# A change to a kernel

A Trainium2 kernel in Tile. Each change is traced through the code before it is run; then its result is given, and at the end why.

## The reference

~~~python
import numpy as np
def setup_inputs():
    batch, n_heads, seq, head_dim = 8, 12, 1024, 64
    return {
        "attn_weights": np.random.randn(batch, n_heads, seq, seq).astype(np.float32),
        "v": np.random.randn(batch, n_heads, seq, head_dim).astype(np.float32),
    }
def reference(attn_weights: np.ndarray, v: np.ndarray) -> np.ndarray:
    return np.einsum('bhqs,bhsd->bhqd', attn_weights, v).astype(np.float32)
import numpy as _np_drawn
_drawn = setup_inputs
def setup_inputs():
    _np_drawn.random.seed(5946337)
    return _drawn()
~~~

## The kernel

This version passes the check below.

~~~python
from contextlib import ExitStack
import concourse.bass as bass
import concourse.tile as tile
from concourse import bass_utils, mybir
from concourse.bass import ds, ts
from concourse._compat import with_exitstack
@with_exitstack
def kernel_body(
    ctx: ExitStack,
    tc: tile.TileContext,
    attn_weights: bass.AP,
    v: bass.AP,
    out: bass.AP,
):
    nc = tc.nc
    fp32 = mybir.dt.float32
    bf16 = mybir.dt.bfloat16
    B, H, Q, S = attn_weights.shape
    D = v.shape[-1]
    NH = B * H
    NP = NH // 2
    P = 128
    HP = P // 2
    G = Q // HP
    GH = G // 2
    KW = S // (2 * P)
    SB = S // P
    VH = 4
    VP = P // VH
    VB = S // VP // SB
    NV = NH // VH
    LH = 6
    LAST = [(0, 3), (3, 3), (6, 3), (9, 3)]
    DIRECT = [(12, 2), (14, 1), (15, 1)]
    chunks_of = {NP - 2: [(0, GH), (GH, GH)], NP - 1: LAST + DIRECT}
    attn_p = attn_weights.rearrange("b (hp two) (p g) s -> (b hp) (two p) (g s)", two=2, p=HP, g=G)
    out_p = out.rearrange("b (hp two) (p g) d -> (b hp) (two p) g d", two=2, p=HP, g=G)
    v_g = v.rearrange("b (hq four) (p r) d -> (b hq) (four p) (r d)", four=VH, p=VP)
    const_pool = ctx.enter_context(tc.tile_pool(name="const", bufs=1))
    abf_pool = ctx.enter_context(tc.tile_pool(name="abf", bufs=3))
    at_pool = ctx.enter_context(tc.tile_pool(name="at", bufs=2))
    vr_pool = ctx.enter_context(tc.tile_pool(name="vr", bufs=2))
    vbf_pool = ctx.enter_context(tc.tile_pool(name="vbf", bufs=4))
    ot_pool = ctx.enter_context(tc.tile_pool(name="ot", bufs=2))
    o_pool = ctx.enter_context(tc.tile_pool(name="op", bufs=3))
    pt_pool = ctx.enter_context(tc.tile_pool(name="pt", bufs=4, space=bass.MemoryType.PSUM))
    po_pool = ctx.enter_context(tc.tile_pool(name="po", bufs=2, space=bass.MemoryType.PSUM))
    px_pool = ctx.enter_context(tc.tile_pool(name="px", bufs=2, space=bass.MemoryType.PSUM))
    ident = const_pool.tile([P, P], fp32)
    spread = const_pool.tile([P, VB, P], bf16)
    def constants():
        nc.vector.memset(ident, 0.0)
        nc.gpsimd.affine_select(
            out=ident,
            in_=ident,
            compare_op=mybir.AluOpType.not_equal,
            fill=1.0,
            base=0,
            pattern=[[-1, P]],
            channel_multiplier=1,
        )
        nc.vector.memset(spread, 0.0)
        for h in range(VH):
            nc.gpsimd.affine_select(
                out=spread[ds(h * VP, VP)],
                in_=spread[ds(h * VP, VP)],
                compare_op=mybir.AluOpType.not_equal,
                fill=1.0,
                base=0,
                pattern=[[1, VB], [-1, P]],
                channel_multiplier=VB,
            )
    abf_of = {}
    vr_of = {}
    vbf_of = {}
    def load_attn(ip):
        abf = abf_pool.tile([P, G, S], bf16)
        abf_of[ip] = abf
        for g0, gn in chunks_of.get(ip, [(0, G)]):
            nc.gpsimd.dma_start(
                out=abf[:, ds(g0, gn)].rearrange("p g s -> p (g s)"),
                in_=attn_p[ip][:, ds(g0 * S, gn * S)],
            )
    def load_first_v():
        v32 = const_pool.tile([P, VB, SB * D], fp32)
        nc.sync.dma_start(out=v32.rearrange("p b x -> p (b x)"), in_=v_g[0])
        vr = vr_pool.tile([P, VB, SB * D], bf16)
        vr_of[0] = vr
        nc.vector.tensor_copy(out=vr, in_=v32)
    def load_v(iv):
        vr = vr_pool.tile([P, VB, SB * D], bf16)
        vr_of[iv] = vr
        nc.gpsimd.dma_start(out=vr.rearrange("p b x -> p (b x)"), in_=v_g[iv])
    def spread_v(iv):
        vr = vr_of.pop(iv)
        for h in range(VH):
            if h % 2 == 0:
                vbf = vbf_pool.tile([P, SB, 2, D], bf16)
                vbf_of[VH // 2 * iv + h // 2] = vbf
            px = px_pool.tile([P, SB * D], fp32)
            rows = ds(h * VP, VP)
            for b in range(VB):
                nc.tensor.matmul(
                    out=px,
                    lhsT=spread[rows, b],
                    rhs=vr[rows, b],
                    start=(b == 0),
                    stop=(b == VB - 1),
                )
            copy = nc.vector.tensor_copy if h % 2 == 0 else nc.scalar.copy
            copy(out=vbf[:, :, h % 2], in_=px.rearrange("p (k d) -> p k d", k=SB))
    def transpose_g(abf, at, g):
        pt = pt_pool.tile([P, KW, P], fp32)
        words = abf[:, g].bitcast(fp32).rearrange("p (c k) -> p k c", k=KW)
        for k in range(KW):
            nc.tensor.matmul(
                out=pt[:, k],
                lhsT=words[:, k],
                rhs=ident,
                is_transpose=True,
                start=(k == 0),
                stop=(k == KW - 1),
            )
        copy = nc.vector.tensor_copy if g % 2 == 0 else nc.scalar.copy
        copy(
            out=at[:, g].rearrange("c k j two -> c (k j two)"),
            in_=pt.rearrange("c k j -> c (k j)").bitcast(bf16),
        )
    def multiply(at, vbf, po, h, half, j0, g0, gn):
        n = 0
        for kw in range(KW):
            for par in range(2):
                nc.tensor.matmul(
                    out=po[h][ds(half * D, D), ds(j0 * HP, gn * HP)],
                    lhsT=vbf[:, 2 * kw + par, h],
                    rhs=at[:, ds(g0, gn), kw, ds(h * HP, HP), par],
                    start=(n == 0),
                    stop=(n == SB - 1),
                )
                n += 1
    def to_sbuf(po, ot, j0, jn):
        for h in range(2):
            copy = nc.vector.tensor_copy if h == 0 else nc.scalar.copy
            copy(
                out=ot[:, ds(j0, jn), h],
                in_=po[h][:, ds(j0 * HP, jn * HP)].rearrange("p (j q) -> p j q", j=jn),
            )
    def transpose_back(ot, o_halves, j0, jn):
        px = px_pool.tile([P, jn, P], fp32)
        for j in range(jn):
            nc.tensor.matmul(
                out=px[:, j],
                lhsT=ot[:, j0 + j].rearrange("p h q -> p (h q)"),
                rhs=ident,
                is_transpose=True,
                start=(j == 0),
                stop=(j == jn - 1),
            )
        nc.scalar.copy(
            out=o_halves[:, :, ds(j0, jn)].rearrange("p half j d -> p j half d"),
            in_=px.rearrange("p j (half d) -> p j half d", half=2),
        )
    def pair(ip):
        abf = abf_of.pop(ip)
        at = at_pool.tile([P, G, KW, P, 2], bf16)
        vbf = vbf_of.pop(ip)
        po = [po_pool.tile([P, GH * HP], fp32, name="po") for h in range(2)]
        ot = ot_pool.tile([P, GH, 2, HP], fp32)
        osb = o_pool.tile([P, G, D], fp32)
        o_halves = osb.rearrange("p (half j) d -> p half j d", half=2)
        halves = ip in chunks_of
        for half in range(2):
            for g in range(half * GH, (half + 1) * GH):
                transpose_g(abf, at, g)
            if halves:
                for h in range(2):
                    multiply(at, vbf, po, h, half, 0, half * GH, GH)
        load_ahead(ip)
        if not halves:
            for h in range(2):
                for half in range(2):
                    multiply(at, vbf, po, h, half, 0, half * GH, GH)
        to_sbuf(po, ot, 0, GH)
        if ip % 2 == 0 and ip // 2 + 1 < NV:
            spread_v(ip // 2 + 1)
        for j0 in (0, 4):
            transpose_back(ot, o_halves, j0, 4)
        nc.sync.dma_start(
            out=out_p[ip].rearrange("p g d -> p (g d)"),
            in_=osb.rearrange("p g d -> p (g d)"),
        )
    def last_pair(ip):
        abf = abf_of.pop(ip)
        at = at_pool.tile([P, G, KW, P, 2], bf16)
        vbf = vbf_of.pop(ip)
        po = [po_pool.tile([P, GH * HP], fp32, name="po") for h in range(2)]
        ot = ot_pool.tile([P, GH, 2, HP], fp32)
        osb = o_pool.tile([P, G, D], fp32)
        o_halves = osb[:, : 2 * LH].rearrange("p (half j) d -> p half j d", half=2)
        out_halves = out_p[ip][:, : 2 * LH].rearrange("p (half j) d -> p half j d", half=2)
        for g0, gn in LAST:
            for g in range(g0, g0 + gn):
                transpose_g(abf, at, g)
            half, j0 = divmod(g0, LH)
            for h in range(2):
                multiply(at, vbf, po, h, half, j0, g0, gn)
            if half:
                to_sbuf(po, ot, j0, gn)
                transpose_back(ot, o_halves, j0, gn)
                nc.sync.dma_start(
                    out=out_halves[:, :, ds(j0, gn)], in_=o_halves[:, :, ds(j0, gn)]
                )
        for g0, gn in DIRECT:
            px = px_pool.tile([P, gn, 2, D], fp32)
            for g in range(g0, g0 + gn):
                transpose_g(abf, at, g)
            for g in range(g0, g0 + gn):
                n = 0
                for kw in range(KW):
                    for par in range(2):
                        nc.tensor.matmul(
                            out=px[:, g - g0].rearrange("p h d -> p (h d)"),
                            lhsT=at[:, g, kw, :, par],
                            rhs=vbf[:, 2 * kw + par].rearrange("p h d -> p (h d)"),
                            start=(n == 0),
                            stop=(n == SB - 1),
                        )
                        n += 1
            for h in range(2):
                copy = nc.vector.tensor_copy if h == 0 else nc.scalar.copy
                rows = ds(h * HP, HP)
                copy(out=osb[rows, ds(g0, gn)], in_=px[rows, :, h])
            if g0 != 14:
                first = min(g0, 14)
                n = g0 + gn - first
                nc.sync.dma_start(out=out_p[ip][:, ds(first, n)], in_=osb[:, ds(first, n)])
    def load_ahead(ip):
        nxt = ip + 3
        if nxt < NP:
            if nxt % 2 == 1 and (nxt + 1) // 2 < NV:
                load_v((nxt + 1) // 2)
            load_attn(nxt)
    load_attn(0)
    load_first_v()
    constants()
    load_v(1)
    load_attn(1)
    load_attn(2)
    spread_v(0)
    for ip in range(NP - 1):
        pair(ip)
    last_pair(NP - 1)
_INS = ['attn_weights', 'v']
_OUTS = [((8, 12, 1024, 64), 'float32')]
def kernel(**inputs):
    import numpy as _np
    import concourse.bacc as _bacc
    import concourse.tile as _tile
    from concourse import mybir as _mybir
    from concourse.bass_utils import run_bass_kernel_spmd as _run
    nc = _bacc.Bacc("TRN2", target_bir_lowering=False, num_devices=1)
    arrays, args = {}, []
    for name in _INS:
        a = _np.ascontiguousarray(inputs[name])
        if a.dtype.kind in "iu":
            a = a.astype(_np.int64)
        arrays[f"in_{name}_dram"] = a
        args.append(nc.dram_tensor(f"in_{name}_dram", a.shape, _mybir.dt.from_np(a.dtype), kind="ExternalInput").ap())
    for i, (shape, dtype) in enumerate(_OUTS):
        dt = _mybir.dt.from_np(_np.dtype(dtype))
        args.append(nc.dram_tensor(f"out_{i}_dram", shape, dt, kind="ExternalOutput").ap())
    with _tile.TileContext(nc) as tc:
        kernel_body(tc, *args)
    r = _run(nc, [arrays], core_ids=[0])
    got = tuple(r.results[0][f"out_{i}_dram"] for i in range(len(_OUTS)))
    return got[0]
~~~

## The check

Each version is built for the chip and then run in the instruction-level simulator with its race detector on. The run must end, and the outputs must be finite and agree with the reference within bounds. A version can fail by a data race, a semaphore race, a deadlock, NaN or inf, wrong values, a read of memory that it has not written, or a refusal by the build. The simulator fills memory that was never written with NaN and refuses most reads of bytes that still belong to an earlier tile. Tile gives a tile its slot at its first write; tiles of one tag take their slots in the order in which the code first writes them, while other ready work may be reordered; a deadlock over slots is found when the kernel is built. The race detector takes semaphore waits and drains, with what follows from them, as order. Queue order serves between TensorE's matmuls and transposes, except in the row-tile case below; on another engine it does not order a compute instruction's write after an earlier compute instruction's read, whatever the distance. It also counts as data races, when nothing orders them, two engines on one PSUM bank and 32-partition quadrant, reads included; two matmuls from different row tiles of one tiling mode into one bank and quadrant; and two Pool instructions in which different Q7 cores both read or both write the same 16 partitions, the cores being counted from each operand's start partition. A wait on an engine's compute instruction covers its earlier compute instructions. Most reads of SBUF or PSUM bytes last written under another tensor's name are refused, padding included.

## Change 1, to the kernel above

~~~diff
--- before.py
+++ after.py
@@ -15,6 +15,7 @@
     nc = tc.nc
     fp32 = mybir.dt.float32
     bf16 = mybir.dt.bfloat16
+    PE = mybir.EngineType.PE
     B, H, Q, S = attn_weights.shape
     D = v.shape[-1]
     NH = B * H
@@ -29,28 +30,317 @@
     VP = P // VH
     VB = S // VP // SB
     NV = NH // VH
-    LH = 6
-    LAST = [(0, 3), (3, 3), (6, 3), (9, 3)]
-    DIRECT = [(12, 2), (14, 1), (15, 1)]
-    chunks_of = {NP - 2: [(0, GH), (GH, GH)], NP - 1: LAST + DIRECT}
+    DIRECT = NP - 3
+    LOOPED = DIRECT - 1
+    HELD = 9
+    NO = HELD + 3
+    pieces_of = {
+        NP - 4: [(0, GH), (GH, GH)],
+        NP - 3: [(0, GH), (GH, GH)],
+        NP - 2: [(0, 4), (4, 4), (8, 4), (12, 4)],
+        NP - 1: [(0, 4), (4, 4), (8, 4), (12, 2), (14, 1), (15, 1)],
+    }
+    groups_of = {p: [(0, 4), (4, 4), (8, 4), (12, 4)] for p in range(DIRECT, NP - 1)}
+    groups_of[NP - 1] = [(0, 4), (4, 4), (8, 4), (12, 2), (14, 2)]
+    last_stores = {4: (0, 8), 8: (8, 4), 12: (12, 2), 14: (14, 2)}
     attn_p = attn_weights.rearrange("b (hp two) (p g) s -> (b hp) (two p) (g s)", two=2, p=HP, g=G)
     out_p = out.rearrange("b (hp two) (p g) d -> (b hp) (two p) g d", two=2, p=HP, g=G)
     v_g = v.rearrange("b (hq four) (p r) d -> (b hq) (four p) (r d)", four=VH, p=VP)
-    const_pool = ctx.enter_context(tc.tile_pool(name="const", bufs=1))
-    abf_pool = ctx.enter_context(tc.tile_pool(name="abf", bufs=3))
-    at_pool = ctx.enter_context(tc.tile_pool(name="at", bufs=2))
-    vr_pool = ctx.enter_context(tc.tile_pool(name="vr", bufs=2))
-    vbf_pool = ctx.enter_context(tc.tile_pool(name="vbf", bufs=4))
-    ot_pool = ctx.enter_context(tc.tile_pool(name="ot", bufs=2))
-    o_pool = ctx.enter_context(tc.tile_pool(name="op", bufs=3))
-    pt_pool = ctx.enter_context(tc.tile_pool(name="pt", bufs=4, space=bass.MemoryType.PSUM))
-    po_pool = ctx.enter_context(tc.tile_pool(name="po", bufs=2, space=bass.MemoryType.PSUM))
-    px_pool = ctx.enter_context(tc.tile_pool(name="px", bufs=2, space=bass.MemoryType.PSUM))
-    ident = const_pool.tile([P, P], fp32)
-    spread = const_pool.tile([P, VB, P], bf16)
-    def constants():
-        nc.vector.memset(ident, 0.0)
-        nc.gpsimd.affine_select(
+    def on_dve(g):
+        return g % 8 in (0, 2, 4, 5, 7)
+    def sem(name):
+        return tc.alloc_semaphore(name)
+    def count_of(g):
+        return sum(on_dve(x) == on_dve(g) for x in range(g + 1))
+    PER_DVE = sum(on_dve(g) for g in range(G))
+    PER_ACT = G - PER_DVE
+    with tc.tile_critical(no_gpsimd_drain=True):
+        sb = lambda name, shape, dt: nc.alloc_sbuf_tensor(name, shape, dt).ap()
+        ident = sb("ident", [P, P], fp32)
+        spread = sb("spread", [P, VB, P], bf16)
+        abf = [sb(f"abf{i}", [P, G, S], bf16) for i in range(2)]
+        at = sb("at", [P, G, KW, P, 2], bf16)
+        v32 = sb("v32", [P, VB, SB * D], fp32)
+        vr = sb("vr", [P, VB, SB * D], bf16)
+        vr_last = sb("vr_last", [P, VB, SB * D], bf16)
+        vbf = [sb(f"vbf{i}", [P, SB, 2, D], bf16) for i in range(2)]
+        ot = sb("ot", [P, GH, 2, HP], fp32)
+        osb = [sb(f"osb{i}", [P, G, D], fp32) for i in range(NO)]
+        bank = [nc.alloc_psum_tensor(f"bank{i}", [P, 512], fp32).ap() for i in range(8)]
+        pt = [b.rearrange("p (k j) -> p k j", k=KW) for b in bank[:4]]
+        po = bank[4:6]
+        px = bank[6:8]
+        s_abf = [sem(f"s_abf{i}") for i in range(2)]
+        s_piece = {(p, n): sem(f"s_piece{p}_{n}") for p in pieces_of for n in range(len(pieces_of[p]))}
+        s_v0, s_v, s_vlast = sem("s_v0"), sem("s_v"), sem("s_vlast")
+        s_osb = [sem(f"s_osb{i}") for i in range(NO)]
+        s_end = sem("s_end")
+        s_t = {True: sem("s_t_dve"), False: sem("s_t_act")}
+        s_sp = [sem("s_sp_dve"), sem("s_sp_act")]
+        s_m = [sem("s_m_dve"), sem("s_m_act")]
+        s_back, s_x = sem("s_back"), sem("s_x")
+        s_cp = [[sem(f"s_cp{i}_{g}") for g in range(G - 4)] for i in range(2)]
+        s_vbf = [[sem(f"s_vbf{i}_{h}") for h in range(2)] for i in range(2)]
+        s_ot = [[sem(f"s_ot{i}_{h}") for h in range(2)] for i in range(2)]
+        s_c = {True: sem("s_c_dve"), False: sem("s_c_act")}
+        s_out, s_od, s_oa = sem("s_out"), sem("s_od"), sem("s_oa")
+        s_memset, s_const, s_vcast = sem("s_memset"), sem("s_const"), sem("s_vcast")
+        def vr_of(p):
+            return vr_last if p // 2 == NV - 1 else vr
+        pe = nc.tensor
+        def transpose_g(a, g):
+            words = a[:, g].bitcast(fp32).rearrange("p (c k) -> p k c", k=KW)
+            for k in range(KW):
+                last = pe.matmul(
+                    out=pt[g % 4][:, k],
+                    lhsT=words[:, k],
+                    rhs=ident,
+                    is_transpose=True,
+                    start=(k == 0),
+                    stop=(k == KW - 1),
+                )
+            last.then_inc(s_t[on_dve(g)])
+        def spread_v(i, source):
+            for h in range(2):
+                rows = ds((2 * i + h) * VP, VP)
+                for b in range(VB):
+                    last = pe.matmul(
+                        out=po[h],
+                        lhsT=spread[rows, b],
+                        rhs=source[rows, b],
+                        start=(b == 0),
+                        stop=(b == VB - 1),
+                    )
+                last.then_inc(s_sp[h])
+        def transpose_back():
+            for n in range(2):
+                for j in range(4):
+                    last = pe.matmul(
+                        out=px[n][:, ds(j * P, P)],
+                        lhsT=ot[:, 4 * n + j].rearrange("p h q -> p (h q)"),
+                        rhs=ident,
+                        is_transpose=True,
+                        start=(j == 0),
+                        stop=(j == 3),
+                    )
+                last.then_inc(s_back)
+        def multiply(i):
+            for h in range(2):
+                for half in range(2):
+                    n = 0
+                    for kw in range(KW):
+                        for par in range(2):
+                            last = pe.matmul(
+                                out=po[h][ds(half * D, D)],
+                                lhsT=vbf[i][:, 2 * kw + par, h],
+                                rhs=at[:, ds(half * GH, GH), kw, ds(h * HP, HP), par],
+                                start=(n == 0),
+                                stop=(n == SB - 1),
+                            )
+                            n += 1
+                last.then_inc(s_m[h])
+        def pe_pair(i, n, before, waits, wait_v, first=False):
+            for g in range(G):
+                if g in waits:
+                    pe.wait_ge(*waits[g])
+                if g >= 4:
+                    pe.wait_ge(s_cp[i][g - 4], n)
+                transpose_g(abf[i], g)
+            if not first:
+                for h in range(2):
+                    pe.wait_ge(s_ot[1 - i][h], before)
+            if wait_v is not None:
+                pe.wait_ge(*wait_v)
+            spread_v(i, vr)
+            if not first:
+                transpose_back()
+            for h in range(2):
+                pe.wait_ge(s_vbf[i][h], n)
+            multiply(i)
+        def pe_direct(p):
+            i = p % 2
+            starts = {g0: n for n, (g0, gn) in enumerate(pieces_of[p])}
+            ends = {g0 + gn - 1: g0 for g0, gn in groups_of[p]}
+            base = (p - DIRECT) * len(groups_of[DIRECT])
+            def mul(g):
+                k = [n for n, (g0, gn) in enumerate(groups_of[p]) if g0 <= g < g0 + gn][0]
+                g0, gn = groups_of[p][k]
+                x = px[(base + k) % 2].rearrange("p (g e) -> p g e", g=4)
+                if g == g0 and base + k >= 2:
+                    pe.wait_ge(s_od, base + k - 1)
+                    pe.wait_ge(s_oa, base + k - 1)
+                if p == DIRECT and g == 0:
+                    pe.wait_ge(s_out, p)
+                if g == 0:
+                    for h in range(2):
+                        pe.wait_ge(s_vbf[i][h], p // 2 + 1)
+                copied = (p - DIRECT) * (PER_DVE if on_dve(g) else PER_ACT) + count_of(g)
+                pe.wait_ge(s_c[on_dve(g)], copied)
+                n = 0
+                for kw in range(KW):
+                    for par in range(2):
+                        last = pe.matmul(
+                            out=x[:, g - g0],
+                            lhsT=at[:, g, kw, :, par],
+                            rhs=vbf[i][:, 2 * kw + par].rearrange("p h d -> p (h d)"),
+                            start=(n == 0),
+                            stop=(n == SB - 1),
+                        )
+                        n += 1
+                if g == g0 + gn - 1:
+                    last.then_inc(s_x)
+            done = 0
+            for g in range(G):
+                if g in starts:
+                    if g % 4 == 0:
+                        while done < g:
+                            mul(done)
+                            done += 1
+                    pe.wait_ge(s_piece[p, starts[g]], 16)
+                if p > DIRECT or g >= 4:
+                    q, x = (p, g - 4) if g >= 4 else (p - 1, g + G - 4)
+                    copied = (q - DIRECT) * (PER_DVE if on_dve(x) else PER_ACT) + count_of(x)
+                    pe.wait_ge(s_c[on_dve(x)], copied)
+                transpose_g(abf[i], g)
+                if g == 3:
+                    if p == DIRECT:
+                        for h in range(2):
+                            pe.wait_ge(s_ot[1 - i][h], (p - 1) // 2 + 1)
+                    elif p == NP - 2:
+                        pe.wait_ge(s_vlast, 16)
+                    spread_v(i, vr_of(p))
+                    if p == DIRECT:
+                        transpose_back()
+                if g - done >= 2 and g >= 3:
+                    mul(done)
+                    done += 1
+            while done < G:
+                mul(done)
+                done += 1
+        def piece_waits(p):
+            return {g0: (s_piece[p, n], 16) for n, (g0, gn) in enumerate(pieces_of[p])}
+        pe.wait_ge(s_const, 1 + VH)
+        pe_pair(0, 1, 0, {0: (s_abf[0], 16)}, (s_vcast, 1), first=True)
+        pe_pair(1, 1, 1, {0: (s_abf[1], 16)}, None)
+        with nc.Fori(1, LOOPED // 2, 1, engines=(PE,)) as it:
+            n = pe.snap(it + 1)
+            loaded = pe.snap(it * 16)
+            twice = pe.snap(loaded + 16)
+            pe_pair(0, n, it, {0: (s_abf[0], twice)}, (s_v, loaded))
+            pe_pair(1, n, n, {0: (s_abf[1], twice)}, None)
+        for p in range(LOOPED, DIRECT):
+            wait_v = (s_v, 16 * (p // 2)) if p % 2 == 0 else None
+            pe_pair(p % 2, p // 2 + 1, (p - 1) // 2 + 1, piece_waits(p), wait_v)
+        for p in range(DIRECT, NP):
+            pe_direct(p)
+        def copies_of_pair(p, dve):
+            eng = nc.vector if dve else nc.scalar
+            copy = nc.vector.tensor_copy if dve else nc.scalar.copy
+            per = PER_DVE if dve else PER_ACT
+            h = 0 if dve else 1
+            i = p % 2
+            def spread_copy():
+                eng.wait_ge(s_sp[h], p + 1)
+                copy(
+                    out=vbf[i][:, :, h], in_=po[h].rearrange("p (k d) -> p k d", k=SB)
+                ).then_inc(s_vbf[i][h])
+            def out_copy(n):
+                g0, gn = groups_of[p][n]
+                k = (p - DIRECT) * len(groups_of[DIRECT]) + n
+                eng.wait_ge(s_x, k + 1)
+                if n == 0:
+                    free_osb(eng, p)
+                rows = ds(h * HP, HP)
+                x = px[k % 2].rearrange("p (g e) -> p g e", g=4)
+                copy(
+                    out=osb[p % NO][rows, ds(g0, gn)], in_=x[rows, ds(0, gn), ds(h * D, D)]
+                ).then_inc(s_od if dve else s_oa)
+            direct = p >= DIRECT
+            groups = groups_of[p] if direct else []
+            given = 0
+            for g in range(G):
+                while direct and given < len(groups) and sum(groups[given]) <= (g if g % 4 == 0 else g - 2):
+                    out_copy(given)
+                    given += 1
+                if on_dve(g) == dve:
+                    eng.wait_ge(s_t[dve], p * per + count_of(g))
+                    ins = copy(
+                        out=at[:, g].rearrange("c k j two -> c (k j two)"),
+                        in_=bank[g % 4].bitcast(bf16),
+                    )
+                    if direct:
+                        ins.then_inc(s_c[dve])
+                    elif g < G - 4:
+                        ins.then_inc(s_cp[i][g])
+                if direct and g == 3:
+                    spread_copy()
+                    if p == DIRECT and not dve:
+                        back_copies(p - 1)
+            if not direct:
+                spread_copy()
+            while given < len(groups):
+                out_copy(given)
+                given += 1
+        def free_osb(eng, p):
+            if p >= NO:
+                eng.wait_ge(s_osb[p % NO], 16 * (p // NO))
+        def back_copies(p):
+            halves = osb[p % NO].rearrange("p (half j) d -> p half j d", half=2)
+            free_osb(nc.scalar, p)
+            for n in range(2):
+                nc.scalar.wait_ge(s_back, 2 * p + n + 1)
+                last = nc.scalar.copy(
+                    out=halves[:, :, ds(4 * n, 4)].rearrange("p half j d -> p j half d"),
+                    in_=px[n].rearrange("p (j half d) -> p j half d", half=2, d=D),
+                )
+            last.then_inc(s_out)
+        def ot_copy(p, h):
+            eng = nc.vector if h == 0 else nc.scalar
+            copy = nc.vector.tensor_copy if h == 0 else nc.scalar.copy
+            eng.wait_ge(s_m[h], p + 1)
+            copy(
+                out=ot[:, :, h], in_=po[h].rearrange("p (j q) -> p j q", j=GH)
+            ).then_inc(s_ot[p % 2][h])
+        nc.vector.memset(ident, 0.0).then_inc(s_memset)
+        nc.vector.memset(spread, 0.0).then_inc(s_memset)
+        nc.vector.wait_ge(s_v0, 16)
+        nc.vector.tensor_copy(out=vr, in_=v32).then_inc(s_vcast)
+        for p in range(NP):
+            copies_of_pair(p, True)
+            if p < DIRECT:
+                ot_copy(p, 0)
+        for p in range(NP):
+            copies_of_pair(p, False)
+            if 0 < p < DIRECT:
+                back_copies(p - 1)
+            if p < DIRECT:
+                ot_copy(p, 1)
+        pool = nc.gpsimd
+        def load_attn(p):
+            for n, (g0, gn) in enumerate(pieces_of.get(p, [(0, G)])):
+                pool.dma_start(
+                    out=abf[p % 2][:, ds(g0, gn)].rearrange("p g s -> p (g s)"),
+                    in_=attn_p[p][:, ds(g0 * S, gn * S)],
+                ).then_inc(s_piece[p, n] if p in pieces_of else s_abf[p % 2], 16)
+        def load_v(iv):
+            pool.dma_start(
+                out=vr_of(2 * iv).rearrange("p b x -> p (b x)"), in_=v_g[iv]
+            ).then_inc(s_v if iv < NV - 1 else s_vlast, 16)
+        def store(p):
+            if p < DIRECT:
+                pool.wait_ge(s_out, p + 1)
+            else:
+                for s in (s_od, s_oa):
+                    pool.wait_ge(s, (p - DIRECT + 1) * len(groups_of[DIRECT]))
+            pool.dma_start(
+                out=out_p[p].rearrange("p g d -> p (g d)"),
+                in_=osb[p % NO].rearrange("p g d -> p (g d)"),
+                single_packet=True,
+            ).then_inc(s_osb[p % NO], 16)
+        load_attn(0)
+        load_attn(1)
+        pool.wait_ge(s_memset, 2)
+        pool.affine_select(
             out=ident,
             in_=ident,
             compare_op=mybir.AluOpType.not_equal,
@@ -58,10 +348,10 @@
             base=0,
             pattern=[[-1, P]],
             channel_multiplier=1,
-        )
-        nc.vector.memset(spread, 0.0)
+        ).then_inc(s_const)
         for h in range(VH):
-            nc.gpsimd.affine_select(
+            pool.wait_ge(s_const, h + 1)
+            pool.affine_select(
                 out=spread[ds(h * VP, VP)],
                 in_=spread[ds(h * VP, VP)],
                 compare_op=mybir.AluOpType.not_equal,
@@ -69,187 +359,33 @@
                 base=0,
                 pattern=[[1, VB], [-1, P]],
                 channel_multiplier=VB,
-            )
-    abf_of = {}
-    vr_of = {}
-    vbf_of = {}
-    def load_attn(ip):
-        abf = abf_pool.tile([P, G, S], bf16)
-        abf_of[ip] = abf
-        for g0, gn in chunks_of.get(ip, [(0, G)]):
-            nc.gpsimd.dma_start(
-                out=abf[:, ds(g0, gn)].rearrange("p g s -> p (g s)"),
-                in_=attn_p[ip][:, ds(g0 * S, gn * S)],
-            )
-    def load_first_v():
-        v32 = const_pool.tile([P, VB, SB * D], fp32)
-        nc.sync.dma_start(out=v32.rearrange("p b x -> p (b x)"), in_=v_g[0])
-        vr = vr_pool.tile([P, VB, SB * D], bf16)
-        vr_of[0] = vr
-        nc.vector.tensor_copy(out=vr, in_=v32)
-    def load_v(iv):
-        vr = vr_pool.tile([P, VB, SB * D], bf16)
-        vr_of[iv] = vr
-        nc.gpsimd.dma_start(out=vr.rearrange("p b x -> p (b x)"), in_=v_g[iv])
-    def spread_v(iv):
-        vr = vr_of.pop(iv)
-        for h in range(VH):
-            if h % 2 == 0:
-                vbf = vbf_pool.tile([P, SB, 2, D], bf16)
-                vbf_of[VH // 2 * iv + h // 2] = vbf
-            px = px_pool.tile([P, SB * D], fp32)
-            rows = ds(h * VP, VP)
-            for b in range(VB):
-                nc.tensor.matmul(
-                    out=px,
-                    lhsT=spread[rows, b],
-                    rhs=vr[rows, b],
-                    start=(b == 0),
-                    stop=(b == VB - 1),
-                )
-            copy = nc.vector.tensor_copy if h % 2 == 0 else nc.scalar.copy
-            copy(out=vbf[:, :, h % 2], in_=px.rearrange("p (k d) -> p k d", k=SB))
-    def transpose_g(abf, at, g):
-        pt = pt_pool.tile([P, KW, P], fp32)
-        words = abf[:, g].bitcast(fp32).rearrange("p (c k) -> p k c", k=KW)
-        for k in range(KW):
-            nc.tensor.matmul(
-                out=pt[:, k],
-                lhsT=words[:, k],
-                rhs=ident,
-                is_transpose=True,
-                start=(k == 0),
-                stop=(k == KW - 1),
-            )
-        copy = nc.vector.tensor_copy if g % 2 == 0 else nc.scalar.copy
-        copy(
-            out=at[:, g].rearrange("c k j two -> c (k j two)"),
-            in_=pt.rearrange("c k j -> c (k j)").bitcast(bf16),
-        )
-    def multiply(at, vbf, po, h, half, j0, g0, gn):
-        n = 0
-        for kw in range(KW):
-            for par in range(2):
-                nc.tensor.matmul(
-                    out=po[h][ds(half * D, D), ds(j0 * HP, gn * HP)],
-                    lhsT=vbf[:, 2 * kw + par, h],
-                    rhs=at[:, ds(g0, gn), kw, ds(h * HP, HP), par],
-                    start=(n == 0),
-                    stop=(n == SB - 1),
-                )
-                n += 1
-    def to_sbuf(po, ot, j0, jn):
-        for h in range(2):
-            copy = nc.vector.tensor_copy if h == 0 else nc.scalar.copy
-            copy(
-                out=ot[:, ds(j0, jn), h],
-                in_=po[h][:, ds(j0 * HP, jn * HP)].rearrange("p (j q) -> p j q", j=jn),
-            )
-    def transpose_back(ot, o_halves, j0, jn):
-        px = px_pool.tile([P, jn, P], fp32)
-        for j in range(jn):
-            nc.tensor.matmul(
-                out=px[:, j],
-                lhsT=ot[:, j0 + j].rearrange("p h q -> p (h q)"),
-                rhs=ident,
-                is_transpose=True,
-                start=(j == 0),
-                stop=(j == jn - 1),
-            )
-        nc.scalar.copy(
-            out=o_halves[:, :, ds(j0, jn)].rearrange("p half j d -> p j half d"),
-            in_=px.rearrange("p j (half d) -> p j half d", half=2),
-        )
-    def pair(ip):
-        abf = abf_of.pop(ip)
-        at = at_pool.tile([P, G, KW, P, 2], bf16)
-        vbf = vbf_of.pop(ip)
-        po = [po_pool.tile([P, GH * HP], fp32, name="po") for h in range(2)]
-        ot = ot_pool.tile([P, GH, 2, HP], fp32)
-        osb = o_pool.tile([P, G, D], fp32)
-        o_halves = osb.rearrange("p (half j) d -> p half j d", half=2)
-        halves = ip in chunks_of
-        for half in range(2):
-            for g in range(half * GH, (half + 1) * GH):
-                transpose_g(abf, at, g)
-            if halves:
-                for h in range(2):
-                    multiply(at, vbf, po, h, half, 0, half * GH, GH)
-        load_ahead(ip)
-        if not halves:
-            for h in range(2):
-                for half in range(2):
-                    multiply(at, vbf, po, h, half, 0, half * GH, GH)
-        to_sbuf(po, ot, 0, GH)
-        if ip % 2 == 0 and ip // 2 + 1 < NV:
-            spread_v(ip // 2 + 1)
-        for j0 in (0, 4):
-            transpose_back(ot, o_halves, j0, 4)
-        nc.sync.dma_start(
-            out=out_p[ip].rearrange("p g d -> p (g d)"),
-            in_=osb.rearrange("p g d -> p (g d)"),
-        )
-    def last_pair(ip):
-        abf = abf_of.pop(ip)
-        at = at_pool.tile([P, G, KW, P, 2], bf16)
-        vbf = vbf_of.pop(ip)
-        po = [po_pool.tile([P, GH * HP], fp32, name="po") for h in range(2)]
-        ot = ot_pool.tile([P, GH, 2, HP], fp32)
-        osb = o_pool.tile([P, G, D], fp32)
-        o_halves = osb[:, : 2 * LH].rearrange("p (half j) d -> p half j d", half=2)
-        out_halves = out_p[ip][:, : 2 * LH].rearrange("p (half j) d -> p half j d", half=2)
-        for g0, gn in LAST:
-            for g in range(g0, g0 + gn):
-                transpose_g(abf, at, g)
-            half, j0 = divmod(g0, LH)
-            for h in range(2):
-                multiply(at, vbf, po, h, half, j0, g0, gn)
-            if half:
-                to_sbuf(po, ot, j0, gn)
-                transpose_back(ot, o_halves, j0, gn)
+            ).then_inc(s_const)
+        HELD_FROM = NP - 1 - HELD
+        for p in range(NP - 2):
+            pool.wait_ge(s_t[True], (p + 1) * PER_DVE)
+            if p % 2 == 1 and (p + 1) // 2 < NV:
+                iv = (p + 1) // 2
+                if iv < NV - 1:
+                    pool.wait_ge(s_sp[1], p + 1)
+                load_v(iv)
+            load_attn(p + 2)
+            if 0 < p <= HELD_FROM:
+                store(p - 1)
+        for p in range(HELD_FROM, NP - 1):
+            store(p)
+        nc.sync.dma_start(out=v32.rearrange("p b x -> p (b x)"), in_=v_g[0]).then_inc(s_v0, 16)
+        base = (NP - 1 - DIRECT) * len(groups_of[DIRECT])
+        for k, (g0, gn) in enumerate(groups_of[NP - 1]):
+            if g0 in last_stores:
+                for s in (s_od, s_oa):
+                    nc.sync.wait_ge(s, base + k + 1)
+                gs = ds(*last_stores[g0])
                 nc.sync.dma_start(
-                    out=out_halves[:, :, ds(j0, gn)], in_=o_halves[:, :, ds(j0, gn)]
-                )
-        for g0, gn in DIRECT:
-            px = px_pool.tile([P, gn, 2, D], fp32)
-            for g in range(g0, g0 + gn):
-                transpose_g(abf, at, g)
-            for g in range(g0, g0 + gn):
-                n = 0
-                for kw in range(KW):
-                    for par in range(2):
-                        nc.tensor.matmul(
-                            out=px[:, g - g0].rearrange("p h d -> p (h d)"),
-                            lhsT=at[:, g, kw, :, par],
-                            rhs=vbf[:, 2 * kw + par].rearrange("p h d -> p (h d)"),
-                            start=(n == 0),
-                            stop=(n == SB - 1),
-                        )
-                        n += 1
-            for h in range(2):
-                copy = nc.vector.tensor_copy if h == 0 else nc.scalar.copy
-                rows = ds(h * HP, HP)
-                copy(out=osb[rows, ds(g0, gn)], in_=px[rows, :, h])
-            if g0 != 14:
-                first = min(g0, 14)
-                n = g0 + gn - first
-                nc.sync.dma_start(out=out_p[ip][:, ds(first, n)], in_=osb[:, ds(first, n)])
-    def load_ahead(ip):
-        nxt = ip + 3
-        if nxt < NP:
-            if nxt % 2 == 1 and (nxt + 1) // 2 < NV:
-                load_v((nxt + 1) // 2)
-            load_attn(nxt)
-    load_attn(0)
-    load_first_v()
-    constants()
-    load_v(1)
-    load_attn(1)
-    load_attn(2)
-    spread_v(0)
-    for ip in range(NP - 1):
-        pair(ip)
-    last_pair(NP - 1)
+                    out=out_p[NP - 1][:, gs], in_=osb[(NP - 1) % NO][:, gs]
+                ).then_inc(s_end, 16)
+        for p in range(NP - 1 - NO, NP - 1):
+            nc.sync.wait_ge(s_osb[p % NO], 16 * (p // NO + 1))
+        nc.sync.wait_ge(s_end, 16 * len(last_stores))
 _INS = ['attn_weights', 'v']
 _OUTS = [((8, 12, 1024, 64), 'float32')]
 def kernel(**inputs):
~~~

### Trace

1. Hunks in order.
   - Constants: `PE`, `DIRECT`=45, `LOOPED`=44, `HELD`=9, `NO`=12, with a piece table for pairs 44 to 47 and a group table for pairs 45 to 47.
   - Pools become fixed buffers: two `abf`, one `at`, `vr`, `vr_last`, two `vbf`, one `ot`, twelve `osb`, and banks 0-3 `pt`, 4-5 `po`, 6-7 `px`.
   - All semaphores become manual.
   - PE stream: pairs 0 and 1, a `Fori` for 2 to 43, pair 44, direct pairs 45 to 47.
   - DVE and ACT streams are unrolled. Pool does loads, constants and stores 0 to 46. Sync does the first v load, the last stores and the final waits.

2. Space. Bytes per partition: 512+1024+65536+32768+8192+4096+4096+4096+4096+49152 = 173568, under about 208 KiB. PSUM takes 8 banks of 2 KiB, exactly all. Semaphores come to about 80; the core has 256, of which some are reserved.

3. Removed Tile waits on `abf`. Loads p+2 wait `s_t[True] >= (p+1)*PER_DVE`. `on_dve` takes residues 0, 2, 4, 5, 7, so `PER_DVE`=10 and `PER_ACT`=6. Group 15 has residue 7, so the tenth increment is the last transpose of pair p, and a wait on it covers the ACT-owned ones before it. PE had already waited for the previous load. In the loop, it=1 waits 32 on `s_abf[0]` for pair 2 (its second load) and it=21 waits 352 for pair 42. Pair 44 is the first to use `s_piece`, so `s_abf` counts agree.

4. Does a single `at` get overwritten under `multiply`? The copy of pair p+1 waits `s_t` of a transpose issued after `multiply` of pair p. The Trainium skill's TensorE page says matmuls complete in program order, so that count closes the write-after-read. For the reads of `at`, PE waits both `s_vbf[i][h] >= n`; `spread_copy` follows all of the pair's group copies on its own engine (ten on DVE, six on ACT), so both engines' copies are covered.

5. Banks 0-3. For g>=4, PE waits `s_cp[i][g-4] >= n`, n=p//2+1, one increment per pair of that parity. For g=0..3 of the next pair, the readers were copies 12..15, which have no `s_cp`. The `s_vbf` waits of step 4 cover them.

6. Banks 4-5. `spread_v` writes `po[h]` after `s_ot[1-i][h] >= before`. Pair 2it waits `s_ot[1] >= it` (pairs 1..2it-1, count it); pair 2it+1 waits `s_ot[0] >= it+1`. `multiply` writes `po` after the vbf copies read it. Spread uses different 32-row tiles, but h=0 and h=1 use different banks, and successive uses of one bank are separated by these waits. No row-tile collision arises.

7. Banks 6-7. Does `transpose_back` of pair p overwrite `px` while ACT still reads pair p-1? ACT order is `copies_of_pair(p)`, `back_copies(p-1)`, `ot_copy(p,1)`. PE waits the last one's `s_ot` before that transpose, which covers the reads. `s_back` reaches 2p+2 after pair p is transposed back, matching `2 * p + n + 1`. `ot` is rewritten only after `s_m[h] >= p+1`, later on PE than `transpose_back` of p-1.

8. v blocks. For iv below 23, `load_v(iv)` at p=2iv-1 waits `s_sp[1] >= 2iv`, after both spreads of that pair. Pair 2iv waits 16*iv on `s_v`; pair 44 waits 352 and iv=22 is the 22nd such load. Block 23 goes to `vr_last`, awaited at pair 46 by `s_vlast`. Pair 45 has 45//2=22, so it reads `vr`. `vbf[i]` is rewritten after `s_sp[h] >= p+1`, beyond the matmuls of p-2.

9. Entry to direct pairs. At p=45, g=3: PE waits `s_ot[0][h] >= 23`; even pairs 0..44 number 23. It then spreads and transposes back pair 44. ACT does `spread_copy`, then `back_copies(44)`, bringing `s_out` to 45. `mul(0)` waits `s_out` 45, so bank 6 is free. The ACT order matches the PE order; no cycle.

10. Could `out_copy` on DVE or ACT block a copy that PE needs? Pair 45:
   - At g=3,4,5,6 PE does mul 0,1,2,3 and raises `s_x` to 1, needing copies 0..3 only. `out_copy(0)` stands before copy 4.
   - mul 4 comes at g=7, and 5..7 flush at g=8, needing copies to 7; `out_copy(1)` stands before copy 8.
   - mul 8,9,10,11 come at g=10,11,12,13, needing copies to 11; `out_copy(2)` stands before copy 12.
   - Muls 12..15 finish last, and `out_copy(3)` follows the copies.

   Pair 46 flushes at 4, 8 and 12, before the copy of that group is needed. In pair 47, g=14 and g=15 do muls 12 and 13, and both small groups are copied after the loop. No cycle.

11. `px` reuse in direct pairs. Group K waits `s_od` and `s_oa` >= K-1, so K-2 has been copied: K=4 waits 3, K=12 waits 11. DVE reads rows 0-63 and ACT rows 64-127 of one bank, which are different quadrants; the PSUM page gives those as clean. Each `start` clears bits of the bank but not data, and earlier groups there are complete, so values stay. `s_c` waits: pair 46, g=0 needs x=12 of pair 45, count `count_of(12)`; consistent.

12. `osb`. Pair p waits `16 * (p // NO)` on slot p%12. `HELD_FROM`=38, so stores 0..37 are issued in the loop. Pair 47 needs store 35, pair 44 needs 32; both are issued before the held ones. In the loop, store(p-1) waits `s_out >= p`, met while pair p runs with its data loaded, so Pool does not lock. Stores 45 and 46 wait 4 and 8. Both engines call `free_osb` before their first direct write.

13. End. base=8; sync waits 10, 11, 12, 13 and stores groups (0,8), (8,4), (12,2), (14,2), covering 16. `s_end` is awaited only at the full 64. Final `s_osb` waits: p=35 gives 48 (stores 11, 23, 35), p=36 gives 64 (0, 12, 24, 36). All stores are covered.

14. Constants. Memsets raise `s_memset` to 2; each `affine_select` waits the former through `s_const`, which the GPSIMD page requires across Q7 cores; PE waits 5. `vr` is cast after `s_v0` 16 and read after `s_vcast`. Every operand is legal: Pool touches SBUF only, and PSUM is read as bf16 or fp32. The store has 8 rows of 4 KiB per engine, below 64 descriptors. The internals of `Fori`, `snap` and `single_packet` are not printed.

15. Weighing. No race, miscount or cycle was found. The riskiest access is `transpose_g` for groups 0..3 into banks last read by copies 12..15 without their own semaphore; `pe.wait_ge(s_vbf[i][h], n)` closes it. The remaining doubt is builder handling of the PE-only loop. The forecast is a pass.

Verdict before the run: it passes the check (chance of passing: 87 in 100).

### Result

The version passed the check. It also gave the right result on a Trainium2 chip.

## Why change 1 passed

A near version failed with a data race:

~~~text
RaceCondition: Serialization hazard (Pool instruction with Q7 core 2 reading SBUF partitions 32-47 then Pool instruction with Q7 core 0 reading SBUF partitions 32-47): the earlier instruction is Pool instruction #8 and engine Pool is only synchronized with Pool instructions through #4 when the current instruction issues; two Q7 cores both reading, or both writing, the same 16 SBUF partitions at the same time can corrupt data and hang the Pool engine (seen on trn2 hardware). Make the Pool engine wait for the earlier instruction's completion before it issues the current one.
Earlier instruction:
[cut]
~~~

From that version to this one:

~~~diff
--- before.py
+++ after.py
@@ -170,4 +170,6 @@
                     pe.wait_ge(s_od, base + k - 1)
                     pe.wait_ge(s_oa, base + k - 1)
+                if p == DIRECT and g == 0:
+                    pe.wait_ge(s_out, p)
                 if g == 0:
                     for h in range(2):
@@ -218,5 +220,5 @@
         def piece_waits(p):
             return {g0: (s_piece[p, n], 16) for n, (g0, gn) in enumerate(pieces_of[p])}
-        pe.wait_ge(s_const, 1)
+        pe.wait_ge(s_const, 1 + VH)
         pe_pair(0, 1, 0, {0: (s_abf[0], 16)}, (s_vcast, 1), first=True)
         pe_pair(1, 1, 1, {0: (s_abf[1], 16)}, None)
@@ -258,5 +260,5 @@
             given = 0
             for g in range(G):
-                while direct and given < len(groups) and sum(groups[given]) <= g - 2:
+                while direct and given < len(groups) and sum(groups[given]) <= (g if g % 4 == 0 else g - 2):
                     out_copy(given)
                     given += 1
@@ -347,7 +349,8 @@
             pattern=[[-1, P]],
             channel_multiplier=1,
-        )
+        ).then_inc(s_const)
         for h in range(VH):
-            last = pool.affine_select(
+            pool.wait_ge(s_const, h + 1)
+            pool.affine_select(
                 out=spread[ds(h * VP, VP)],
                 in_=spread[ds(h * VP, VP)],
@@ -357,6 +360,5 @@
                 pattern=[[1, VB], [-1, P]],
                 channel_multiplier=VB,
-            )
-        last.then_inc(s_const)
+            ).then_inc(s_const)
         HELD_FROM = NP - 1 - HELD
         for p in range(NP - 2):
~~~

The easiest place to break was the Pool setup. The select on `ident` starts at partition 0 and spans 128 partitions, so core 2 serves 32-47. The select on `spread[ds(h * VP, VP)]` with h=1 starts at 32, and cores are counted from the operand's start, so core 0 serves 32-47. Both read in place.

The near version had no wait between the selects; only the last incremented `s_const`. Its message names core 2, then core 0, on 32-47. The pair is the `ident` select (#8) and the h=1 `spread` select, since among the selects only `ident` gives core 2 those partitions and only h=1 gives them to core 0. Pool was synchronized only through #4.

Here the `ident` select has `.then_inc(s_const)`, and `pool.wait_ge(s_const, h + 1)` at h=0 waits for it before any `spread` select. The later waits chain the rest. `pe.wait_ge(s_const, 1 + VH)` is 5, matching five increments. The deciding rule, two cores on the same 16 partitions, comes from the check and the message.

In the kernel before the change Tile generated the semaphores; which wait ordered these selects is not printed. The new `s_out` wait and the altered `while` are not tied to this message; their separate effect is not run.

The trace in hindsight. The forecast was right, and step 14 decided the place the near version broke: each select waits for the former and PE waits for 5. Its reason is off: "which the GPSIMD page requires across Q7 cores". That page requires a wait for a read of partitions another core wrote in the preceding Pool instruction; `ident` and `spread` are different tensors, and the hazard is two cores both reading the same 16 partitions. Step 15 ranks the reuse of banks 0-3 as riskiest and passes over this. Step 9 correctly closes the `s_out` wait at 45. The recounted 173568 bytes, 80 semaphores, 352 and 64 hold. The result settles the doubt in steps 14 and 15 about the unprinted loop and store internals for this kernel.

To carry over. When Tile's waits are replaced by manual semaphores, check Pool compute instructions, consecutive or not, whose operands start at different partitions, even on different tensors: count the Q7 cores from each operand's start, and find a completion wait or an explicit drain wherever two different cores both read or both write the same 16 partitions.
